# A change to a kernel

A Trainium2 kernel in Tile. Each change is traced through the code before it is run; then its result is given, and at the end why.

## The reference

~~~python
import jax, jax.numpy as jnp
from jax import lax
import numpy as np
D_MODEL = 1024
BATCH = 1
SEQ = 512
DEPTH = 1
N_HEADS = 8
HEAD_DIM = 64
D_ATT = N_HEADS * HEAD_DIM
IDX_HEADS = 8
IDX_DIM = 32
TOPK_MAX = 256
Q_BLOCK = 128
D_RNN = 1024
RNN_BLOCKS = 16
RNN_BW = D_RNN // RNN_BLOCKS
CONV_W = 4
LRU_C = 8.0
D_FF = 2816
EPS = 1e-6
SPLITS = (D_ATT, HEAD_DIM, HEAD_DIM, IDX_HEADS * IDX_DIM, IDX_DIM, IDX_HEADS,
          D_RNN, D_RNN, D_MODEL, D_MODEL)
N_IN = sum(SPLITS)
kernel_name = "hybrid_dsa_rglru_macaron"
def rmsnorm(x, g):
    x32 = x.astype(jnp.float32)
    y = x32 * lax.rsqrt(jnp.mean(x32 * x32, axis=-1, keepdims=True) + EPS)
    return (y * g.astype(jnp.float32)).astype(x.dtype)
def swiglu(x, w_gate, w_up, w_down):
    return (jax.nn.silu(x @ w_gate) * (x @ w_up)) @ w_down
def split_columns(z):
    offsets = [int(o) for o in np.cumsum(SPLITS)[:-1]]
    return jnp.split(z, offsets, axis=-1)
def causal_dwconv(x, w, b):
    c = x.shape[-1]
    y = lax.conv_general_dilated(
        x, w[:, None, :], window_strides=(1,), padding=[(CONV_W - 1, 0)],
        dimension_numbers=("NWC", "WIO", "NWC"), feature_group_count=c)
    return y + b
def block_diag_linear(x, w, b):
    bsz, s, _ = x.shape
    xb = x.reshape(bsz, s, RNN_BLOCKS, RNN_BW)
    return jnp.einsum("bsni,nij->bsnj", xb, w).reshape(bsz, s, D_RNN) + b
def rg_lru(x, w_a, b_a, w_x, b_x, lam):
    r = jax.nn.sigmoid(block_diag_linear(x, w_a, b_a).astype(jnp.float32))
    i = jax.nn.sigmoid(block_diag_linear(x, w_x, b_x).astype(jnp.float32))
    log_a = -LRU_C * r * jax.nn.softplus(-lam.astype(jnp.float32))
    a = jnp.exp(log_a)
    u = jnp.sqrt(-jnp.expm1(2.0 * log_a)) * i * x.astype(jnp.float32)
    def combine(left, right):
        a1, b1 = left
        a2, b2 = right
        return a1 * a2, a2 * b1 + b2
    _, h = lax.associative_scan(combine, (a, u), axis=1)
    return h.astype(x.dtype)
def dsa_attention(q, k, v, qi, ki, wi):
    bsz, s = k.shape[0], k.shape[1]
    topk = min(TOPK_MAX, s // 4)
    nb = s // Q_BLOCK
    key_pos = jnp.arange(s)
    def to_blocks(t):
        return jnp.moveaxis(t.reshape((bsz, nb, Q_BLOCK) + t.shape[2:]), 1, 0)
    def one_block(args):
        q_b, qi_b, wi_b, start = args
        q_pos = start + jnp.arange(Q_BLOCK)
        causal = key_pos[None, :] <= q_pos[:, None]
        logits = jnp.einsum("bqhd,bsd->bqhs", qi_b.astype(jnp.float32),
                            ki.astype(jnp.float32)) * (IDX_DIM ** -0.5)
        score = jnp.einsum("bqhs,bqh->bqs", jax.nn.relu(logits), wi_b.astype(jnp.float32))
        score = jnp.where(causal[None], score, -jnp.inf)
        _, idx = lax.top_k(score, topk)
        valid = idx <= q_pos[None, :, None]
        k_sel = jax.vmap(lambda kk, ii: kk[ii])(k, idx)
        v_sel = jax.vmap(lambda vv, ii: vv[ii])(v, idx)
        sc = jnp.einsum("bqhd,bqkd->bqhk", q_b, k_sel).astype(jnp.float32) * (HEAD_DIM ** -0.5)
        sc = jnp.where(valid[:, :, None, :], sc, -jnp.inf)
        p = jax.nn.softmax(sc, axis=-1)
        return jnp.einsum("bqhk,bqkd->bqhd", p.astype(v.dtype), v_sel)
    starts = jnp.arange(nb) * Q_BLOCK
    out = lax.map(one_block, (to_blocks(q), to_blocks(qi), to_blocks(wi), starts))
    return jnp.moveaxis(out, 0, 1).reshape(bsz, s, N_HEADS * HEAD_DIM)
def hybrid_mixer(h, w_in, conv_w, conv_b, rg_wa, rg_ba, rg_wx, rg_bx, rg_lam,
                 w_att_proj, w_rnn_proj, w_out):
    bsz, s, _ = h.shape
    z = h @ w_in
    q, k, v, qi, ki, wi, xr, gr, ga_logit, gr_logit = split_columns(z)
    att = dsa_attention(q.reshape(bsz, s, N_HEADS, HEAD_DIM), k, v,
                        qi.reshape(bsz, s, IDX_HEADS, IDX_DIM), ki,
                        wi * (IDX_HEADS ** -0.5))
    xr = causal_dwconv(xr, conv_w, conv_b)
    rnn = rg_lru(xr, rg_wa, rg_ba, rg_wx, rg_bx, rg_lam) * jax.nn.gelu(gr)
    merged = (jax.nn.sigmoid(ga_logit) * (att @ w_att_proj)
              + jax.nn.sigmoid(gr_logit) * (rnn @ w_rnn_proj))
    return merged @ w_out
def setup_inputs(seed: int = 0) -> dict:
    key = jax.random.key(seed)
    ks = jax.random.split(key, 24)
    f32 = jnp.float32
    def w(k, shape, fan_in):
        return jax.random.normal(k, shape, f32) * (fan_in ** -0.5)
    def gain(k, shape):
        return 1.0 + 0.01 * jax.random.normal(k, shape, f32)
    u = jax.random.uniform(ks[13], (DEPTH, D_RNN), f32, minval=0.9, maxval=0.999)
    a0 = u ** (1.0 / LRU_C)
    lam = jnp.log(a0) - jnp.log1p(-a0)
    return {
        "x": jax.random.normal(ks[0], (BATCH, SEQ, D_MODEL), f32),
        "ffn1_norm": gain(ks[1], (DEPTH, D_MODEL)),
        "ffn1_wg": w(ks[2], (DEPTH, D_MODEL, D_FF), D_MODEL),
        "ffn1_wu": w(ks[3], (DEPTH, D_MODEL, D_FF), D_MODEL),
        "ffn1_wd": w(ks[4], (DEPTH, D_FF, D_MODEL), D_FF),
        "mix_norm": gain(ks[5], (DEPTH, D_MODEL)),
        "w_in": w(ks[6], (DEPTH, D_MODEL, N_IN), D_MODEL),
        "conv_w": w(ks[7], (DEPTH, CONV_W, D_RNN), CONV_W),
        "conv_b": 0.01 * jax.random.normal(ks[8], (DEPTH, D_RNN), f32),
        "rg_wa": w(ks[9], (DEPTH, RNN_BLOCKS, RNN_BW, RNN_BW), RNN_BW),
        "rg_ba": 0.01 * jax.random.normal(ks[10], (DEPTH, D_RNN), f32),
        "rg_wx": w(ks[11], (DEPTH, RNN_BLOCKS, RNN_BW, RNN_BW), RNN_BW),
        "rg_bx": 0.01 * jax.random.normal(ks[12], (DEPTH, D_RNN), f32),
        "rg_lam": lam,
        "w_att_proj": w(ks[14], (DEPTH, D_ATT, D_MODEL), D_ATT),
        "w_rnn_proj": w(ks[15], (DEPTH, D_RNN, D_MODEL), D_RNN),
        "w_out": w(ks[16], (DEPTH, D_MODEL, D_MODEL), D_MODEL),
        "ffn2_norm": gain(ks[17], (DEPTH, D_MODEL)),
        "ffn2_wg": w(ks[18], (DEPTH, D_MODEL, D_FF), D_MODEL),
        "ffn2_wu": w(ks[19], (DEPTH, D_MODEL, D_FF), D_MODEL),
        "ffn2_wd": w(ks[20], (DEPTH, D_FF, D_MODEL), D_FF),
        "final_norm": gain(ks[21], (D_MODEL,)),
    }
def reference(x, ffn1_norm, ffn1_wg, ffn1_wu, ffn1_wd, mix_norm, w_in, conv_w, conv_b,
              rg_wa, rg_ba, rg_wx, rg_bx, rg_lam, w_att_proj, w_rnn_proj, w_out,
              ffn2_norm, ffn2_wg, ffn2_wu, ffn2_wd, final_norm):
    for l in range(DEPTH):
        x = x + 0.5 * swiglu(rmsnorm(x, ffn1_norm[l]), ffn1_wg[l], ffn1_wu[l], ffn1_wd[l])
        x = x + hybrid_mixer(rmsnorm(x, mix_norm[l]), w_in[l], conv_w[l], conv_b[l],
                             rg_wa[l], rg_ba[l], rg_wx[l], rg_bx[l], rg_lam[l],
                             w_att_proj[l], w_rnn_proj[l], w_out[l])
        x = x + 0.5 * swiglu(rmsnorm(x, ffn2_norm[l]), ffn2_wg[l], ffn2_wu[l], ffn2_wd[l])
    return rmsnorm(x, final_norm)
_drawn_inputs = setup_inputs
def setup_inputs(seed=0):
    import zlib
    import numpy as np
    out = dict(_drawn_inputs(seed))
    spreads = {}
    factors = {'ffn1_norm': 8.0,
     'mix_norm': 7.183,
     'conv_b': 12.101,
     'rg_ba': 64.0,
     'rg_bx': 64.0,
     'ffn2_norm': 55.463,
     'final_norm': 30.109}
    for name, (base, spread) in spreads.items():
        noise = np.random.default_rng([zlib.crc32(name.encode()), seed]).standard_normal(out[name].shape)
        drawn = base * np.exp(spread * noise) if base else spread * noise
        out[name] = __import__('jax').numpy.asarray(drawn.astype(out[name].dtype))
    for name, factor in factors.items():
        out[name] = (out[name] * factor).astype(out[name].dtype)
    return out
~~~

## The kernel

This version passes the check below. Parts that the changes do not touch are left out, as marked.

~~~python
from contextlib import ExitStack
import numpy as np
import concourse.bass as bass
import concourse.tile as tile
from concourse import mybir
from concourse._compat import with_exitstack
from concourse.masks import make_identity
F32 = mybir.dt.float32
F32R = mybir.dt.float32r
AF = mybir.ActivationFunctionType
ALU = mybir.AluOpType
P = 128
# ... lines 13 to 51 left out
class Plan:
# ... lines 53 to 60 left out
    def seen(self, name, by):
        writer = self.writer.get(name)
        if writer is None:
# ... lines 64 to 100 left out
class Planned:
    TABLES = {"Exp": "exp", "Tanh": "exp", "Silu": "silu", "Sqrt": "sqrt", "Sigmoid": "sigmoid"}
# ... lines 103 to 144 left out
def hybrid_kernel(ctx, tc, xt, vec, w1u, w1d, wm, wki, wrg, watt, wrnn, wout, w2u, w2d, gf, out):
    nc = tc.nc
    plan = Plan()
    V, A = plan.engine("DVE", nc.vector), plan.engine("ACT", nc.scalar)
# ... lines 149 to 192 left out
    def wsplit(r, h, l):
        A.activation(h, r, AF.Copy)
# ... lines 195 to 210 left out
    def split(src, h, l):
        A.activation(h, src, AF.Copy)
        V.tensor_sub(l, src, f(h))
    def square(k, sq, E):
        if E is A:
# ... lines 216 to 226 left out
    def norm_tile(k, g, sums=True):
# ... lines 228 to 230 left out
        A.activation(yh, x[k], AF.Copy, scale=col(g, k))
# ... lines 232 to 235 left out
    def norm_steps(*sums, blocks=range(NQ)):
# ... lines 237 to 254 left out
        A.activation(rstd[:, blocks[0] * QB:(blocks[-1] + 1) * QB], pb, AF.Copy)
# ... lines 256 to 258 left out
    lo, hi = slice(0, HS), slice(HS, S)
# ... lines 260 to 277 left out
    def moving_operands(g):
        moving.update((n, []) for n in ("n11", "b21", "t2", "t1", "r", "q", "n22"))
# ... lines 280 to 283 left out
        def rounded(name, src, sign=1.0):
            o = held.pop(0) if len(held) else slot(F32R, "cm")
            moving[name].append(o)
            A.activation(o[:, lo], src, AF.Copy, scale=sign)
            return o, src
        def moved(name, src, soon=False):
# ... lines 290 to 293 left out
            A.activation(o[:, hi], src, AF.Copy, scale=-1.0)
# ... lines 295 to 297 left out
        for j in range(KD // 2):
# ... lines 299 to 313 left out
            moved("t1", a[:, hi], j == KD // 2 - 1)
# ... lines 315 to 320 left out
    def ffn_act(pg, pu):
        tg, tu = work("tg"), slot(F32, "h")
        V.tensor_mul(tg, pg, rstd)
        A.activation(tg, tg, AF.Silu)
# ... lines 325 to 337 left out
    def ffn_up(y, wu, n0, hs, g, waiting=(), given=(), ahead=None, blocks={}, wide=()):
# ... lines 339 to 341 left out
        ws = [W() for _ in range(count)]
        for w, o in enumerate(ws):
            o.j, o.blocks = w % 2, blocks.get(w)
            o.wide = range(1, 8) if o.blocks else wide
# ... lines 346 to 353 left out
        def prepare_direct():
# ... lines 355 to 357 left out
            A.activation(h, r, AF.Copy)
            yield
            V.tensor_sub(l, r, f(h))
        def results_direct(d):
            n, j = direct[d]
            if j == 0:
                gates.append(work("tg"))
                V.tensor_mul(gates[-1], sums[d], rstd)
                A.activation(gates[-1], gates[-1], AF.Silu)
# ... lines 367 to 381 left out
        def load():
            w = loaded[0]
            loaded[0] += 1
            o = ws[w]
# ... lines 386 to 399 left out
            Q.dma_start(o.a22, v[:, H:])
            yield
            G.dma_start(o.s1, v[:, H:], accum_op=ALU.add)
            G.dma_start(o.s3, u[:, :H], accum_op=ALU.add)
        stream = []
        for w in range(count):
            stream += [(1, w), (2, w)] + [(4, w - 1)] * (w > 0) + [(6, w)]
            stream += [(3, w - 1)] * (w > 0) + [(5, w), (7, w)]
        w = count - 1
        stream[-3:] = [(5, w), (7, w), (3, w - 1), (4, w), (3, w)]
        units = []
        def add_weights(i):
            p, w = stream[i] if i < len(stream) else (0, 0)
            o = ws[w]
            if o.blocks:
                return
            if p == 6:
                o.s2 = slot(F32, "s2")
                V.tensor_add(o.s2, o.s1, o.x[0])
            if p == 3 and 6 not in o.wide:
                o.s4 = slot(F32, "s4")
                V.tensor_add(o.s4, o.s2, o.x[1])
        def formed(i):
            return i < len(stream) and ws[stream[i][1]].blocks
        def fetch_pair(i):
            if formed(i) or formed(i + 1):
                r = pairs[i // 2] = raw.tile([P, WMAX], F32, tag="raw", name=nm("wr"))
                for n in range(2):
                    if formed(i + n):
                        p, b = stream[i + n][0], formed(i + n)
                        s_ = {1: b.a11, 2: b.a12, 3: b.s4, 4: b.a22, 5: b.s1, 6: b.s2, 7: b.s3}[p]
                        Q.dma_start(r[:, n * H:(n + 1) * H], s_)
        def prepare(i):
            if i < LEAD:
                add_weights(i)
            if i + 1 >= LEAD:
                add_weights(i + 1)
            p, w = stream[i]
            o = ws[w]
            even = i // 2 * 2
            if i % 2 == 0:
                units.append([wsp.tile([P, WMAX], F32R, tag=t, name=nm(t)) for t in ("wh", "wl")])
            if formed(even) and formed(even + 1):
                if i % 2 == 0:
                    wsplit(pairs.pop(i // 2), *units[-1])
                    fetch_pair(i + 2 * RAWS)
                return
            h, l = (t[:, i % 2 * H:(i % 2 + 1) * H] for t in units[i // 2])
            if formed(i):
                wsplit(pairs[i // 2][:, i % 2 * H:(i % 2 + 1) * H], h, l)
            else:
                wsplit({1: lambda: o.x[0], 2: lambda: o.x[1], 6: lambda: o.s2, 5: lambda: o.s1, 7: lambda: o.s3,
                        4: lambda: o.a22, 3: lambda: o.s4}[p](), h, l)
            if p == 6 and 6 in o.wide and not o.blocks:
                o.s4 = o.s2
                G.dma_start(o.s4, o.a12, accum_op=ALU.add)
            if i % 2:
                fetch_pair(even + 2 * RAWS)
        def products(i):
            p, w = stream[i]
            o = ws[w]
            if p == 1:
                o.beta = psum("mm")
            elif p == 2:
                o.p2 = psum("aux")
            elif p == 5:
                o.gamma = psum("aux")
            both = {2: lambda: o.p2, 5: lambda: o.gamma, 3: lambda: o.gamma}.get(p, lambda: o.beta)()
            acc_ = both[:, lo]
            h, l = (t[:, i % 2 * H:(i % 2 + 1) * H] for t in units[i // 2])
            starts, opens = p in (1, 2, 5), dict(skip_group_check=p not in (1, 2, 5))
            ms = moving[{1: "n11", 2: "b21", 6: "t2", 5: "t1", 7: "r", 4: "q", 3: "n22"}[p]]
            for j, m in enumerate(ms if p in o.wide else ()):
                T.matmul(both, h[:, j * P:(j + 1) * P], m, start=starts and j == 0, stop=False, **opens)
            for j, m in enumerate(ms):
                c = slice(j * P, (j + 1) * P)
                if p not in o.wide:
                    T.matmul(acc_, h[:, c], m[:, lo], start=starts and j == 0, stop=False, **opens)
                    T.matmul(acc_, h[:, c], m[:, hi], start=False, stop=False, **opens)
                T.matmul(acc_, l[:, c], m[:, lo], start=False, stop=j == KD // 2 - 1, **opens)
# ... lines 480 to 486 stand in the diff
            V.tensor_add(o, t[:, lo], t[:, hi])
        def results(p, o, first):
            if p == 1:
                o.t1, o.t2 = (work("tg"), work("tg")) if o.j == 0 else (awork("tu"), awork("tu"))
                if p in o.wide:
                    o.c = slot(F32, "c")
                    A.activation(o.c, o.beta, AF.Copy)
                else:
                    A.activation(o.t1[:, lo], o.beta[:, lo], AF.Copy)
            elif p == 2:
                if 1 in o.wide:
                    V.tensor_sub(o.c, o.p2, o.c)
                    joined(o.t1[:, lo], o.c)
                    return
                V.tensor_sub(o.t1[:, lo], o.p2[:, lo], o.t1[:, lo])
                if p in o.wide:
                    V.tensor_add(o.t1[:, lo], o.t1[:, lo], o.p2[:, hi])
            elif p == 6:
# ... lines 505 to 511 stand in the diff
                if 5 in o.wide:
                    V.tensor_add(o.t2[:, hi], o.t2[:, hi], o.gamma[:, hi])
                if o.j:
                    o.h2 = slot(F32, "h")
                    V.tensor_mul(o.h2[:, hi], o.t2[:, hi], first.t2[:, hi])
                else:
                    function(o.t2[:, hi], o)
            elif p == 4:
                if o.j:
                    V.tensor_mul(o.h2[:, lo], o.beta[:, lo], first.t2[:, lo])
                else:
                    A.activation(o.t2[:, lo], o.beta[:, lo], AF.Silu)
            elif p == 3:
                V.scalar_tensor_tensor(o.t1[:, hi], o.gamma[:, lo], -1.0, o.t1[:, hi], op0=ALU.mult, op1=ALU.subtract)
                if p in o.wide:
                    V.tensor_sub(o.t1[:, hi], o.t1[:, hi], o.gamma[:, hi])
                if o.j:
                    o.h1 = slot(F32, "h")
                    V.tensor_mul(o.h1, o.t1, first.t1)
                    hs.extend((o.h1, o.h2))
                else:
                    function(o.t1, o)
        def copies(p, o):
            if p == 1:
                o.t1, o.t2 = (work("tg"), work("tg")) if o.j == 0 else (awork("tu"), awork("tu"))
                o.c = slot(F32, "c")
                A.activation(o.c, o.beta, AF.Copy)
            elif p == 6:
                o.e = slot(F32, "e")
                A.activation(o.e, o.beta, AF.Copy)
            elif p == 7:
                o.g = slot(F32, "c")
                A.activation(o.g, o.beta, AF.Copy)
            elif p == 4:
                A.activation(o.t2[:, lo], o.beta[:, hi], AF.Copy)
        def reads(p, o, first):
            if p == 2:
                V.tensor_sub(o.c, o.p2, o.c)
                joined(o.t1[:, lo], o.c)
            elif p == 7:
                V.tensor_add(o.g, o.gamma, o.g)
                joined(o.t2[:, hi], o.g)
                if o.j:
                    o.h2 = slot(F32, "h")
                    V.tensor_mul(o.h2[:, hi], o.t2[:, hi], first.t2[:, hi])
                else:
                    function(o.t2[:, hi], o)
            elif p == 4:
                V.tensor_add(o.t2[:, lo], o.beta[:, lo], o.t2[:, lo])
                if o.j:
                    V.tensor_mul(o.h2[:, lo], o.t2[:, lo], first.t2[:, lo])
                else:
                    function(o.t2[:, lo], o)
            elif p == 3:
                V.tensor_add(o.e, o.gamma, o.e)
                V.scalar_tensor_tensor(o.t1[:, hi], o.e[:, lo], -1.0, o.e[:, hi], op0=ALU.mult, op1=ALU.subtract)
                if o.j:
                    o.h1 = slot(F32, "h")
                    V.tensor_mul(o.h1, o.t1, first.t1)
                    hs.extend((o.h1, o.h2))
                else:
                    function(o.t1, o)
        def step(i):
            ready = functions[:]
            functions.clear()
            p, w = stream[i - 1] if i else (0, 0)
            o, first = ws[w], ws[w - 1]
            if p and o.blocks:
                copies(p, o)
                if p in (2, 3):
                    reads(p, o, first)
            elif p:
                results(p, o, first)
            if i + LEAD < len(stream):
                prepare(i + LEAD)
# ... lines 587 to 593 stand in the diff
            together(prepare_direct(), prepare_direct())
            operands, norm = moving_operands(g), norm_steps(acc)
            for d, (n, j) in enumerate(direct):
                sums.append(psum(("aux", "mm")[n % 2]))
                if d == 1:
                    norm_rest(norm)
                    hs.extend(ffn_act(*p) for p in waiting)
                gemm(sums[d], split_[d], y, range(KD), last=False, upto=KD // 2)
                steps = [results_direct(d - 1)] if d else []
                if d + 2 < len(direct):
                    together(prepare_direct(), *steps)
                    fetch()
                else:
                    together(*steps)
                    for i in range(2):
                        prepare(2 * (d + 2 - len(direct)) + i)
                if d == 0:
                    for _ in range(3):
                        next(norm)
                if d in (4, 6):
                    load_ = load()
                if d >= 4:
                    next(load_, None)
                if d > 1:
                    next(operands, None)
                gemm(sums[d], split_[d], y, range(KD), first=False, since=KD // 2)
                if d > 1:
                    next(operands, None)
            for _ in operands:
                pass
            for i in range(len(stream)):
                products(i)
                if not i:
                    together(results_direct(len(direct) - 1))
                step(i)
                if i + LEAD < len(stream):
                    pass
                elif not ahead or i + LEAD - len(stream) < PLAIN - f0:
                    halve(hs, f0 + i + LEAD - len(stream))
                if ahead:
                    ahead(i - len(stream))
                if i % 14 == 12 and i // 14 < f0:
                    halve(hs, i // 14)
                if blocks and i % 2 == 0:
                    sums_until(SUMS_PART + (1 - SUMS_PART) * min(1.0, i / SUMS_STEPS))
                if i % 7 == 1 and loaded[0] < count - len(blocks):
                    load_ = load()
                next(load_, None)
            step(len(stream))
            assert not functions
    def halve(hs, n):
        if type(hs[n]) is not tuple:
            hh, hl = slot(F32R, "hh"), slot(F32R, "hl")
            split(hs[n], hh, hl)
            hs[n] = hh, hl
    class Down:
        pass
    def down_blocks(wd):
        part = lambda b, j: wd[b * (PAIRS // 2) + j // 2][:, j % 2 * S:(j % 2 + 1) * S]
        return [Blocks(*(part(b, j) for b in range(4))) for j in range(PAIRS)]
    def block_down(hs, wd, sums, blocks=None):
        d = Down()
        steps = [("D", 0, k) for k in range(PLAIN)] + [(p, j) for p in (1, 2, 5) for j in range(PAIRS)]
        for p in (6, 3):
            for j in range(PAIRS):
                steps += [(p, j)] + [("D", 1, (6, 3).index(p) * 2 + j // 3)] * (j in (2, 5))
        steps += [(7, j) for j in range(PAIRS)] + [("D", 1, k) for k in (4, 5)] + [(4, j) for j in range(PAIRS)]
        index = {s: i for i, s in enumerate(steps)}
        tasks = {}
        def task(i, *fs):
            tasks.setdefault(i, []).extend(fs)
        def block(b, j):
            i, half = b * (PAIRS // 2) + j // 2, j % 2 * S
            return wd[i][:, half:half + S]
        units, turned, ra, raws, s3, ones = {}, {}, {}, {}, {}, {}
        def source(i):
            if steps[i][0] == "D":
                _, h, k = steps[i]
                return wd[2 * PAIRS + h * (PLAIN // 2) + k // 2][:, k % 2 * S:(k % 2 + 1) * S]
            p, j = steps[i]
# ... lines 674 to 704 left out
        def operand(p, j, soon):
            def make():
# ... lines 707 to 709 left out
                A.activation(o[:, lo], src, AF.Copy, scale=sign)
# ... lines 711 to 714 left out
                else:
                    A.activation(o[:, hi], src, AF.Copy, scale=-1.0)
# ... lines 717 to 818 left out
    A.activation(warm, epst, AF.Silu)
# ... lines 820 to 851 left out
    ffn_up(y, w1u, 2, hs, V_G1, ((WP[0], WP[1]), (WP[2], pu)), AH[1:], d1.tasks_at, wide=WIDE1)
# ... lines 853 to 875 left out
        A.activation(e, z, AF.Exp, scale=-1.0)
# ... lines 877 to 907 left out
    def mixer_begin():
        if len(mixer_begun) < len(jobs):
# ... lines 910 to 912 left out
            if m == P:
                A.activation(h[:, :n * P], r[:, :n * P], AF.Copy)
            else:
                v = lambda t, w: t[:, :n * w].rearrange("p (k c) -> p k c", c=w)
                rv, hv = v(r, m), v(h, P)
                A.activation(hv[:, :, 0:m], rv, AF.Copy)
                A.activation(hv[:, :, m:64], rv[:, :, 0:64 - m], AF.Copy)
# ... lines 920 to 973 left out
    def norm_round(k, c):
# ... lines 975 to 978 left out
        A.activation(y[k][0][:, c], x[k][:, c], AF.Copy, scale=col(V_GM, k))
# ... lines 980 to 1026 left out
    def gate_weights(t):
# ... lines 1028 to 1032 left out
        A.activation(h, r, AF.Copy)
# ... lines 1034 to 1048 left out
    def due(item, slack=None):
        if item[0] is None:
# ... lines 1051 to 1060 left out
        if slack is not None and which != "PE" and plan.time[which] > now + slack * (1 + (which == "ACT") * AS):
# ... lines 1062 to 1139 left out
    def head(qb, half, j, out, before):
# ... lines 1141 to 1168 left out
        A.activation(pm[:, :nk], pm[:, :nk], AF.Copy, scale=st[:, 2:3])
# ... lines 1170 to 1182 left out
        A.activation(pth[:, :qb + 1, c], p3, AF.Copy)
# ... lines 1184 to 1198 left out
        lo = att("lo")
        A.activation(lo[0:64, :], po[64:128, :], AF.Copy)
# ... lines 1201 to 1233 left out
    def run_jobs():
        ws = mixer_ws
        mixer_fetch()
        mixer_fetch()
        for i, job in enumerate(jobs):
# ... lines 1239 to 1244 left out
            for k in range(n):
                if m == P:
                    mm3(ps, ws[i], slice(k * P, (k + 1) * P), ys[k], k == 0, k == n - 1)
                else:
                    if k:
                        T.matmul(ps[:m, :], ws[i][0][:, k * P:k * P + m], ys[k][1], start=False, stop=False)
                    T.matmul(ps[:64 + m, :], ws[i][0][:, k * P:k * P + 64 + m], ys[k][0], start=k == 0, stop=k == n - 1)
                    if not k:
                        T.matmul(ps[:m, :], ws[i][0][:, k * P:k * P + m], ys[k][1], start=False, stop=False)
# ... lines 1254 to 1267 left out
                if k == n - 1:
                    ws[i] = None
# ... lines 1270 to 1284 left out
    def index_key(ps):
# ... lines 1286 to 1295 left out
        for g in range(2):
            A.activation(KI[32 * g:32 * g + 32, :], kw[0:32, :], AF.Copy)
# ... lines 1298 to 1303 left out
    def index_query(t):
        def then(ps):
# ... lines 1306 to 1311 left out
            A.activation(qh, qf, AF.Copy)
# ... lines 1313 to 1324 left out
    def normalize():
# ... lines 1326 to 1328 left out
        for k in range(KD):
# ... lines 1330 to 1334 left out
            A.activation(h, t, AF.Copy)
# ... lines 1336 to 1339 left out
    def key_value(ps):
# ... lines 1341 to 1351 left out
        for o in (slice(0, 64), slice(64, 128)):
            A.activation(KH[o, :], kv[0:64, :], AF.Copy)
# ... lines 1354 to 1356 left out
        A.activation(vvv[:, :, 0:64], pvv, AF.Copy)
# ... lines 1358 to 1363 left out
    def query(t):
        def then(ps):
# ... lines 1366 to 1368 left out
            for j in range(2):
                A.activation(QS[2 * t + j][o[j], :], ps[o[j], :], AF.Copy, scale=-1.0)
# ... lines 1371 to 1381 left out
    def recurrent(t):
        def then(ps):
# ... lines 1384 to 1393 left out
            A.activation(xh, xc, AF.Copy)
# ... lines 1395 to 1444 left out
    def gelu_gate(t):
        def then(ps):
# ... lines 1447 to 1449 left out
            A.activation(ge, ps, AF.Copy)
# ... lines 1451 to 1466 left out
            for ge in rnn:
                yield waits("ACT", ge, slots=2)
                rh, rl = slot(F32R, "rh"), slot(F32R, "rl")
                A.activation(rh, ge, AF.Copy)
# ... lines 1471 to 1497 left out
    def merge_att(ps):
# ... lines 1499 to 1507 left out
        A.activation(mh, sg, AF.Copy)
# ... lines 1509 to 1527 left out
    def split_attention():
        while active or todo:
            yield waits("SP")
        for at in ATT:
            yield waits("ACT", at, slots=2)
            h, l = slot(F32R, "ath"), slot(F32R, "atl")
            A.activation(h, at, AF.Copy)
# ... lines 1535 to 1566 left out
    def turn(k):
# ... lines 1568 to 1573 left out
        for h in range(2):
            A.activation(xr[h][:, :, k * P:(k + 1) * P], ps[:, h * HS:(h + 1) * HS].rearrange("p (m c) -> p m c", m=2), AF.Copy)
# ... lines 1576 to 1624 left out
    def squares(m, half, ss, E=A):
        sq, r = work("sq"), rows(m, half)
        if E is A:
# ... lines 1628 to 1646 left out
    def scaled(m, E=Q):
        rs, o = norms[m][:, 0:1], [slot(F32, "o") for _ in range(2)]
        A.activation(o[0], rows(m, 0), AF.Copy, scale=rs)
# ... lines 1650 to 1663 left out
    ffn_up(y2, w2u, 0, hs, V_G2, ahead=tasks_at, blocks=BLOCKS2U, wide=WIDE)
# ... lines 1665 to 1739 left out
~~~

## The check

Each version is built for the chip and then run in the instruction-level simulator with its race detector on. The run must end, and the outputs must be finite and agree with the reference within bounds. A version can fail by a data race, a semaphore race, a deadlock, NaN or inf, wrong values, a read of memory that it has not written, or a refusal by the build. The simulator fills memory that was never written with NaN and refuses most reads of bytes that still belong to an earlier tile. Tile gives a tile its slot at its first write; tiles of one tag take their slots in the order in which the code first writes them, while other ready work may be reordered; a deadlock over slots is found when the kernel is built.

## Change 1, to the kernel above

~~~diff
--- before.py
+++ after.py
@@ -480,7 +480,7 @@
         functions = []
         def function(t, o):
             if o.wide:
-                functions.append(t)
+                functions.append((t, t, AF.Silu))
             else:
                 A.activation(t, t, AF.Silu)
         def joined(o, t):
@@ -505,7 +505,10 @@
                 if p in o.wide:
                     A.activation(o.t1[:, hi], o.beta[:, hi], AF.Copy)
                     V.tensor_add(o.beta[:, lo], o.beta[:, lo], o.t1[:, hi])
-                A.activation(o.t1[:, hi], o.beta[:, lo], AF.Copy)
+                if p in o.wide and o is not ws[0] and o is not ws[-1]:
+                    functions.append((o.t1[:, hi], o.beta[:, lo], AF.Copy))
+                else:
+                    A.activation(o.t1[:, hi], o.beta[:, lo], AF.Copy)
             elif p == 7:
                 A.activation(o.t2[:, hi], o.beta[:, lo], AF.Copy)
                 V.tensor_add(o.t2[:, hi], o.gamma[:, lo], o.t2[:, hi])
@@ -587,7 +590,7 @@
             if p and o.blocks and p not in (2, 3):
                 reads(p, o, first)
             for t in ready:
-                A.activation(t, t, AF.Silu)
+                A.activation(*t)
         with tc.manual_schedule(engines=ENGINES):
             for _ in range(len(raws), RAWS + len(raws)):
                 fetch()
~~~

### Trace

1. Hunks in order.
- Hunk 1: `functions` now holds triples `(t, t, AF.Silu)`.
- Hunk 2: in `results`, `p == 6`, the copy from `o.beta[:, lo]` (PSUM, tag "mm") to `o.t1[:, hi]` (SBUF) is queued for wide inner `w`, and stays direct for `ws[0]`, `ws[-1]` and the non-wide case.
- Hunk 3: `step` unpacks the triple with `A.activation(*t)`.

No tile, tag or shape is added.

2. Is every queue entry a triple? The printed appends are the one in `function` and the new one. `ready = functions[:]` takes them before `results` runs, so an entry queued in step i is issued at the end of step i+1. The tuple binds the slices when appended, so later names cannot change them. This closes.

3. The stream by hand. For w=0 the order is 1,2,6,5,7 at indices 0 to 4. For inner w it is 1,2,4(w-1),6,3(w-1),5,7 from index 7w-2. With w=1: (1)5, (2)6, (4,0)7, (6)8, (3,0)9, (5)10, (7)11. `results(6)` runs in step 9, after products(9). The queued copy comes at the end of step 10, after products(10) = (5,1), which writes `o.gamma`, another PSUM tile. products(11) = (7,1) is the next to accumulate into `beta`. Is the copy still before it? Yes: `products(i)` precedes `step(i)`, so step 10 is emitted before products(11), and Tile derives the read-before-write dependency on `beta`. For general w: 6 at 7w+1, copy at step 7w+3, product 7 at 7w+4.

4. The edges. For w=0, 6 is at 2 and 7 at 4; a queued copy would be issued in step 4, after products(4) had added to `beta`, a wrong value. `o is not ws[0]` prevents it. For the last w, `stream[-3:] = [(5, w), (7, w), (3, w - 1), (4, w), (3, w)]` puts 5,7 straight after 6, with the same hazard; `o is not ws[-1]` prevents it. The second last w keeps (3,w-1),(5,w),(7,w) after its 6, so it is safe.

5. Who touches `o.t1[:, hi]` in the gap? It holds the temporary copy of `beta[:, hi]`, and `V.tensor_add(o.beta[:, lo], o.beta[:, lo], o.t1[:, hi])` reads that first. In step 7w+3 `results` handles (3,w-1), on `ws[w-1].t1` and `ws[w-2].t1`. The next reader of this half is `results(3, w)`, whose product stands in the next group (w=1: index 16), so it follows. The vector add and the queued copy keep their order through both tiles. No stale value arises.

6. Blocks. A w with `o.blocks` goes through `copies` and `reads`, which never append this copy. A neighbouring block w-1 would bring its own `e` and `t1` work into the gap and, with `o.j` set, the product `h1` with `first.t1`; none of it is on the `t1` or `beta` of w. This closes.

7. Legality: ScalarE reads fp32 PSUM and writes fp32 SBUF, exactly as before. The Trainium skill's PSUM page makes engines sharing a bank and quadrant a collision; `beta` accesses of ACT, DVE and PE are ordered by Tile's tracking, and (5,w) uses another live PSUM tile.

8. ACT neighbours. The copy now stands behind `prepare(i + LEAD)`, and ScalarE is strict FIFO by the skill's tensor engine page. Can that `wsplit` wait for products(7w+4), which itself waits for the copy? The direct loop prepares units 0 to 3 ahead, which indicates LEAD=4. In step 10 `prepare(14)` opens unit 7. With three "wh" slots it replaces unit 4 (products 8, 9), already emitted and independent of the copy. With two slots it replaces unit 5 (products 10, 11), and product 11 waits for the copy: a cycle. The buffer count of `wsp` is left out, so this cannot be settled. Units i/2 and i/2+1 are held when a third is opened, which fits three slots, without proving it.

9. Other waits in front of the copy: `wsplit` sources come from DMAs and DVE sums, and the Silus in `ready` come from older results. Those printed lines show no dependence on product (7,w).

10. The end: `assert not functions` follows `step(len(stream))`. The last w queues no copy, and the final (3) result with `o.j` set queues nothing. With `count` of pairs `o.j` is 1 there. This closes.

11. Weighing: data order holds at first, inner and last w. The riskiest access is the late read of `beta[:, lo]`, closed by step 7w+3 preceding products(7w+4) and by the two edge exclusions. The residual risk is a cycle through the weight slots, dependent on an unprinted count. The forecast is a pass, with deadlock as the alternative.

Verdict before the run: it passes the check (chance of passing: 75 in 100).

### Result

The version passed the check.

## Why change 1 passed

A near version gave wrong values:

~~~text
output 0 (1, 512, 1024): relative error 5.082e-01 (under 2e-2 is asked for); farthest at (0, 479, 845): -76.47356414794922 for 35.03875732421875
~~~

From that version to this one:

~~~diff
--- before.py
+++ after.py
@@ -506,4 +506,5 @@
                     A.activation(o.t1[:, hi], o.beta[:, hi], AF.Copy)
                     V.tensor_add(o.beta[:, lo], o.beta[:, lo], o.t1[:, hi])
+                if p in o.wide and o is not ws[0] and o is not ws[-1]:
                     functions.append((o.t1[:, hi], o.beta[:, lo], AF.Copy))
                 else:
~~~

The delicate point is when the queued copy reads `o.beta[:, lo]`. An entry queued by `results` in one step is issued by `A.activation(*t)` in the next, and `products(i)` is emitted before `step(i)`. Phase 7 then accumulates into the same `o.beta`.

For an inner w, phase 6 is at index 7w+1, the copy is issued in step 7w+3, and phase 7 is at 7w+4. The product of `(3, w - 1)` supplies the spare step, so Tile orders the read before the accumulation.

At w=0, phase 6 is at index 2 and phase 7 at index 4. A queued copy would come in step 4, after products(4). The last w has the same order 6, 5, 7, because `stream[-3:] = [(5, w), (7, w), (3, w - 1), (4, w), (3, w)]` moves phase 3 later. `o is not ws[0] and o is not ws[-1]` keeps these two on the direct copy.

The near version lacks that test and queues every wide w, so for the edges `o.t1[:, hi]` takes a sum that already holds the phase 7 product. That fits its finite relative error of 5.082e-01; the message names no copy, and `WIDE`, `WIDE1` and `BLOCKS2U` are left out, so it cannot be told whether one edge or both contributed. The deciding rule is emission order in the code: an ordered access can still read a later value.

On a chip. No chip run of this version is shown, and a pass in the simulator leaves that open.

The trace in hindsight. The forecast was right. Steps 3 and 4 decided it: the indices 7w+1, 7w+3 and 7w+4 recount correctly, as do 2 and 4 at w=0, and the near version's run bears out step 4 for at least one edge.

Step 8 is false in "prepares units 0 to 3 ahead": `prepare(2 * (d + 2 - len(direct)) + i)` covers stream indices 0 to 3, which are the pair units 0 and 1.

Step 8 also rested on the left-out slot count of `wsp` and on an inferred LEAD; the pass settles that no slot cycle arises here. Step 10 assumed an even `count`, which is not printed; the pass shows the final assertion holds.

To carry over. When a copy out of an accumulator is deferred by a step, list the stream indices of the copy and of the next accumulation for the first, inner and last trips; a reordered tail or a missing neighbour can remove the spare step.
